# A change to a kernel

A Trainium2 kernel in raw Bass. Each change is traced through the code before it is run; then its result is given, and at the end why.

## The inputs

From the reference program:

~~~python
D_MODEL = 2048
BATCH = 1
SEQ = 256
DEPTH = 1
MIX_WIDTH = D_MODEL
HGRN_HEADS = 8
HGRN_KDIM = 128
HGRN_VDIM = MIX_WIDTH // 2 // HGRN_HEADS
HGRN_CHUNK = 64
ATTN_HEADS = 8
ATTN_HEAD_DIM = MIX_WIDTH // 2 // ATTN_HEADS
IDX_HEADS = 16
IDX_DIM = 64
DSA_TOPK = 256
DSA_QBLOCK = 64
N_MEM = 256
CROSS_HEADS = 4
CROSS_HEAD_DIM = 128
CROSS_WIDTH = CROSS_HEADS * CROSS_HEAD_DIM
D_FF = 4 * D_MODEL
EPS = 1e-6
HG_K = HGRN_HEADS * HGRN_KDIM
HG_V = HGRN_HEADS * HGRN_VDIM
ATT_W = ATTN_HEADS * ATTN_HEAD_DIM
SPLIT_SIZES = (HG_K, HG_K, HG_V, HG_V, ATT_W, ATT_W, ATT_W, IDX_HEADS * IDX_DIM, IDX_DIM, IDX_HEADS)
SPLIT_POINTS = tuple(int(p) for p in np.cumsum(SPLIT_SIZES)[:-1])
IN_WIDTH = int(sum(SPLIT_SIZES))
OUT_WIDTH = HG_V + ATT_W
DEPTH_2 = 2
MEM_LEN = 256
HEAD_DIM = 128
MIX_W = D_MODEL
MEM_HEADS = 4
MEM_W = MEM_HEADS * HEAD_DIM
POOL_W = MIX_W - MEM_W
POOL_WINDOWS = (2, 4, 8, 16)
POOL_GROUPS = len(POOL_WINDOWS)
POOL_GC = POOL_W // POOL_GROUPS
def setup_inputs(seed=0):
    out = dict(first_inputs(seed))
    for name, value in second_inputs(seed + 1).items():
        if name != "x":
            out[name + "_2"] = value
    return out
def setup_inputs(seed=0):
    import zlib
    import numpy as np
    out = dict(_drawn_inputs(seed))
    spreads = {}
    factors = {'hgrn_lb_logits': 8.0,
     'hgrn_onorm': 5.572,
     'attn_qnorm': 8.0,
     'attn_knorm': 8.0,
     'norm_cross': 8.0,
     'mem_norm': 8.0,
     'xq_norm': 8.0,
     'xk_norm': 8.0,
     'norm_mlp': 3.155,
     'norm_g_2': 2.871,
     'mem_norm_g_2': 8.0,
     'a_pool_scale_2': 4.517,
     'kv_norm_g_2': 8.0,
     'cmp_pe_2': 6.907}
    for name, (base, spread) in spreads.items():
        noise = np.random.default_rng([zlib.crc32(name.encode()), seed]).standard_normal(out[name].shape)
        drawn = base * np.exp(spread * noise) if base else spread * noise
        out[name] = __import__('jax').numpy.asarray(drawn.astype(out[name].dtype))
    for name, factor in factors.items():
        out[name] = (out[name] * factor).astype(out[name].dtype)
    return out
~~~

## The kernel

This version passes the check below. Parts that the changes do not touch are left out, as marked.

~~~python
from contextlib import ExitStack
import concourse.bass as bass
from concourse import mybir
F32 = mybir.dt.float32
I32 = mybir.dt.int32
F32R = mybir.dt.float32r
ALU = mybir.AluOpType
ACT = mybir.ActivationFunctionType
AX = mybir.AxisListType.X
P = 128
D = 2048
KT = D // P
T = 256
# ... lines 14 to 18 left out
RING = 4
CHUNK = 2048
UNITS = 4
# ... lines 22 to 26 left out
CMP_LEN, CMP_STRIDE = 32, 16
N_CMP = (T - CMP_LEN) // CMP_STRIDE + 1
# ... lines 29 to 39 left out
class Gemm:
    def __init__(self, b0, blocks, g0, groups, rows, width):
        self.b0, self.blocks, self.g0, self.groups, self.rows, self.width = b0, blocks, g0, groups, rows, width
        self.units = 8 * blocks // groups
    def made(self, n=0):
        return 8 * self.b0 + self.units * (n + 1)
# ... lines 46 to 48 left out
def plan_stream():
    order = [("hgrn_qf", 4, 4), ("hgrn_v", 2, 2), ("gate_q_k", 6, 6), ("idx_q", 2, 2), ("idx_tail", 1, 1, 4, 80),
# ... lines 51 to 53 left out
             *((f"{side}{part}", 4, 4) for part in range(4) for side in ("up", "down")),
             ("pool_qm", 1, 1), ("pool_zm", 1, 1), ("pool_in", 6, 6), ("pool_mix", 1, 4, 3, 384), ("out0", 4, 4),
             ("cmp_kv", 2, 2), ("sel_k", 1, 1), ("sel_v", 1, 1), ("win_k", 1, 1), ("win_v", 1, 1),
             ("cmp_hid_k", 1, 1, 8, 256), ("cmp_hid_v", 1, 1, 8, 256),
             ("nsa_gate", 1, 1, 4, 36), ("nsa_q", 3, 3), ("nsa_zq", 3, 3), ("nsa_qm", 1, 1), ("nsa_zm", 1, 1),
             ("out1", 4, 4)]
    plan, b, g = {}, 0, 0
    for name, blocks, groups, *shape in order:
        plan[name] = Gemm(b, blocks, g, groups, *(shape or (4, 512)))
        b += blocks
        g += groups
    return plan
def build_program(nc, a):
    PLAN = plan_stream()
    ctx = ExitStack()
    with ctx:
        def sb(name, shape, dt=F32):
            return ctx.enter_context(nc.sbuf_tensor(name, shape, dt))
        def sem(name):
            return ctx.enter_context(nc.semaphore(name))
# ... lines 74 to 80 stand in the diff
        ring = sb("ring", [P, RING, CHUNK])
        w_high = sb("w_high", [P, UNITS, CHUNK // 2], F32R)
        w_low = sb("w_low", [P, UNITS, CHUNK // 2], F32R)
        scratch = sb("scratch", [P, 6144])
        heads_scratch = sb("heads_scratch", [P, 3072])
        ident = sb("ident", [P, P])
        ones = sb("ones", [P, P])
        gains = sb("gains", [P, 2, P])
        pe_cols = sb("pe_cols", [P, 2, CMP_LEN])
# ... lines 90 to 105 left out
        bank = [ctx.enter_context(nc.psum_tensor(f"bank{i}", [P, 512], F32)) for i in range(8)]
        landed = [sem(f"landed{i}") for i in range(RING)]
        units_used = sem("units_used")
        high_ready = sem("high_ready")
        low_ready = sem("low_ready")
# ... lines 111 to 133 left out
        x_ready = sem("x_ready")
# ... lines 135 to 175 left out
        rope_angle = sem("rope_angle")
        rope_sin = sem("rope_sin")
        rope_swapped = sem("rope_swapped")
        rope_done = sem("rope_done")
# ... lines 180 to 191 stand in the diff
        h_turned = sem("h_turned")
        h_kept = sem("h_kept")
        final_gain_in = sem("final_gain_in")
        final_gained = sem("final_gained")
# ... lines 196 to 200 left out
        G_MIX, G_CROSS, G_MEM, G_MLP, G_2A, G_2B, G_M2A, G_M2B = (slice(16 * i, 16 * i + 16) for i in range(8))
        G_KV, G_FINAL = slice(0, 16), slice(16, 32)
        G_POOL, G_LB = slice(32, 44), slice(44, 60)
# ... lines 204 to 208 left out
        up_flat = heads_scratch[:, 1024:2048]
        up_rows = up_flat.rearrange("p (h n) -> p h n", h=TH)
        down_rows = proj[:, 32:48, :].rearrange("p a t -> p (a t)").rearrange("p (h n) -> p h n", h=TH)
        cross_v, mem_v0, sel_v, win_v, mem_v1 = (values_at(t) for t in (12, 52, 12, 20, 60))
# ... lines 213 to 219 left out
        probs = heads_scratch[:, 0:2048].rearrange("p (b h s) -> p b h s", b=DEEP, h=TH)
        probsT = heads_scratch[:, 2048:3072].rearrange("p (b n) -> p b n", b=2)
# ... lines 222 to 225 left out
        gate_rows = heads_scratch[0:36, 2560:2560 + T]
# ... lines 227 to 235 left out
        def hg_cum(hg):
            return pair_tile(56 + 2 * hg)
        HG_PER = len(LEVELS) + 1
        HG_STEPS = 4 * HG_PER
        hg_reset = scratch[:, 5504:6016]
        level_mask = scratch[:, 4096:4096 + len(LEVELS) * CHUNK_T].rearrange("p (n t) -> p n t", t=CHUNK_T)
        hg_diag = heads_scratch[:, 0:2048].rearrange("p (m t) -> p m t", t=P)
        hg_cross = heads_scratch[:, 2048:3072].rearrange("p (m t) -> p m t", t=P)
# ... lines 244 to 252 stand in the diff
        block = ctx.enter_context(nc.Block())
        norm_pairs = ([(24 + 2 * n, G_QN) for n in range(4)] + [(32 + 2 * n, G_KN) for n in range(4)]
                      + [pair for n in range(2) for pair in ((16 + 2 * n, G_XQ), (8 + 2 * n, G_XK))])
        MIX_PAIRS, CROSS_PAIRS = range(0, 8), range(8, 12)
        BATCH = 4
        def batches(pairs, units):
            starts = pairs[::BATCH]
            return [(n, side_by_side(part, BATCH + 1)) for n, part in zip(starts, side_by_side(units, len(starts)))]
        head_roots = heads_scratch[:, 0:BATCH * 512].rearrange("p (b n) -> p b n", b=BATCH)
# ... lines 262 to 266 left out
        CAUSAL, FULL, CMP = (P, T), (T, T), (N_CMP + 1, N_CMP + 1)
# ... lines 268 to 280 left out
        for h in range(12):
            kv = h // 3
            for branch in range(3):
                q = proj[:, 24 + h, :]
                gate = nsa_gates[:, :, 3 * h + branch]
                if branch == 0:
                    it = Item(q, kcmpT[:, kv * N_CMP:kv * N_CMP + N_CMP + 1], vcmp[:, kv, :], CMP, None,
                              mask=[cmp_mask[:, h_, :] for h_ in range(TH)], gate=gate, last=False)
                elif branch == 1:
                    it = Item(q, proj[:, 8 + kv, :], sel_v[:, :, kv * HD:kv * HD + HD], CAUSAL, None,
                              mask=causal_at, gate=gate, first=False, last=False)
                else:
                    it = Item(q, proj[:, 16 + kv, :], win_v[:, :, kv * HD:kv * HD + HD], CAUSAL, q,
# ... lines 294 to 296 left out
        for h in range(4):
            items.append(Item(proj[:, 48 + h, :], proj[:, 56 + h, :], mem_v1[:, :, h * HD:h * HD + HD],
                              FULL, proj[:, 48 + h, :]))
        MEM1 = range(52, 56)
# ... lines 301 to 307 stand in the diff
            total += n
        def hg_tiles(hg):
            return pair_tile(2 * hg), pair_tile(8 + 2 * hg)
        def pair_tile(n, step=2):
            return proj[:, n:n + step, :].rearrange("p a t -> p (a t)")
        def units_of(*names):
            return [(name, k) for name in names for k in range(8 * PLAN[name].blocks)]
# ... lines 315 to 324 left out
        LEAD_FROM = (0, 0, 0, 1, 2, 3, 4, 5, 6)
        EARLY_LEAD_FROM = tuple(range(9))
        FIRST_LEAD_FROM = (0, 1, 4, 5, 6, 7, 8, 9, 10)
        MLP_SUMS_AT = 9
# ... lines 329 to 334 stand in the diff
        ROPE_NEEDED = {NSA[0]: 6, NSA[1]: len(ROPE_TURNS)}
        HEADS_NORMED = {**{DSA[2 * n]: 5 + n for n in range(4)}, CROSS[0]: 10, CROSS[2]: 12}
        SILU_STEP = 46
        HGRN_OUT_STEPS, IDX_STEPS = 6, IDX_HEADS
# ... lines 339 to 352 left out
        NEW_OPERAND = {"nsa_gate": "nsa"}
        BESIDE_NSA = units_of("nsa_zq", "nsa_qm", "nsa_zm")
        @block.sync
        def _(sp):
# ... lines 357 to 359 left out
            sp.dma_start(tokens[:, :, 0:FIRST_COLS], x_rows[:, :, 0:FIRST_COLS]).then_inc(tokens_in, 16)
            def load_other_gains():
                row = 0
                for name, n, view in (("kv_norm_g_2", 16, "(r c) -> r c"), ("final_g_2", 16, "(r c) -> r c"),
# ... lines 364 to 367 left out
                    sp.dma_start(gain_rows[row:row + n, 1, :], rows).then_inc(gains_rest_in, 16)
                    row += n
                sp.dma_start(gain_rows[0:64, 2, :], a["cmp_pe_2"].rearrange("i l d -> (i l) d")).then_inc(gains_rest_in, 16)
            def stream(name, source):
                g = PLAN[name]
                def block_of(n, b, more):
# ... lines 374 to 380 stand in the diff
                            sp.dma_start(tokens[:, :, FIRST_COLS:D], x_rows[:, :, FIRST_COLS:D]).then_inc(tokens_rest_in, 16)
                        if g.b0 == 0 and isinstance(n, int) and n == 0 and j == 1:
                            load_other_gains()
                        if name == "cross_v" and j == 1:
                            load_second_memory()
                peel = g.blocks if g.blocks < 3 or name == "out0" else int(g.b0 == 0)
                for n in range(peel):
                    block_of(n, g.b0 + n, 0)
                if peel < g.blocks:
                    with sp.Fori(0, g.blocks - peel) as i:
                        block_of(i + peel, g.b0 + peel, i * 8)
# ... lines 392 to 401 left out
            def load_memory():
                sp.wait_ge(hg_done, 4)
                sp.dma_start(tokens, mem_rows).then_inc(tokens_in, 16)
# ... lines 405 to 408 left out
            def load_second_memory():
                sp.wait_ge(rows_turned, 16)
                sp.dma_start(tokens, mem2_rows).then_inc(tokens_in, 16)
# ... lines 412 to 422 left out
            for part in range(4):
                stream(f"up{part}", columns(w_up, part * FF_PART))
                stream(f"down{part}", columns(w_down[part * FF_PART:(part + 1) * FF_PART, :], 0))
            sp.wait_ge(norm_sums, 3)
            sp.dma_start(pos_i[:, :], a["positions_2"]).then_inc(misc_in, 16)
            sp.dma_start(cmp_w2[:, :, :, :], a["cmp_w2_2"].rearrange("i (k p) d -> p i k d", p=P)).then_inc(misc_in, 16)
# ... lines 429 to 442 left out
            stream("win_v", columns(w_kv, 2560))
            w1 = a["cmp_w1_2"].rearrange("i (l p) n -> p i l n", p=P)
            stream("cmp_hid_k", lambda n, j: w1[:, 0, 8 * j:8 * j + 8, :])
            stream("cmp_hid_v", lambda n, j: w1[:, 1, 8 * j:8 * j + 8, :])
            w_b = a["b_w_in_2"].rearrange("l k n -> (l k) n")
            w_b3 = w_b.rearrange("(k p) n -> p k n", p=P)
            stream("nsa_gate", lambda n, j: w_b3[:, 4 * j:4 * j + 4, 1536:1572])
# ... lines 450 to 453 left out
            sp.wait_ge(h_turned, 8)
            sp.wait_ge(x_ready, x_made["nsa"] + 4)
            sp.dma_start(final_gain, spread(a["final_g_2"].rearrange("(o n) -> o n", o=1), 0, P)).then_inc(final_gain_in, 16)
            stream("out1", columns(w_out2[D:2 * D, :], 0))
            out_rows = a["out"].rearrange("a (h p) n -> p (a h) n", p=P)
            for piece, h in ((0, 0), (0, 1), (1, 0)):
                cols = slice(1024 * piece, 1024 * piece + 1024)
                sp.wait_ge(final_rows[h], piece + 1)
                sp.dma_start(out_rows[:, h, cols], tokens[:, h, cols]).then_inc(out_stored, 16)
            sp.wait_ge(out_stored, 64)
        @block.gpsimd
        def _(pool):
# ... lines 466 to 473 left out
            then(pool.memset(ident[:, :], 0.0))
            select(ident[:, :], [[-1, P]], 0, 1, ALU.not_equal, 1.0)
# ... lines 476 to 482 left out
            select(cmp_mask[:, :, :], [[P, TH], [-CMP_STRIDE, 16]], 1 - CMP_LEN, 1, fill=HIDE)
            pool.memset(cmp_mask[:, :, N_CMP], HIDE / 8)
            pool.memset(kcmpT[:, 4 * N_CMP:64], 0.0)
# ... lines 486 to 495 left out
                select(v, [[2 * w, CHUNK_T // w], [0, w]], w - 1, -1)
            then(pool.memset(hg_reset, 1.0))
            v = hg_reset.rearrange("p (c t) -> p c t", t=CHUNK_T)
            pool.memset(v[:, :, 0], 0.0).then_inc(consts_ready, 1)
# ... lines 500 to 514 stand in the diff
                        pool.wait_ge(high_ready, 8 * b + u + 1 + more)
                        for k in range(pieces):
                            part = slice(k * n, k * n + n)
                            first = r0 * g.width + k * n
                            last = pool.tensor_tensor(w_low[:, u % UNITS, part], ring[:, u // 2, first:first + n],
                                                      w_high[:, u % UNITS, part], ALU.subtract)
                        last.then_inc(low_ready, 1)
                peel = g.blocks if g.blocks < 3 else int(g.b0 == 0)
                for n in range(peel):
                    block_of(g.b0 + n, 0)
                if peel < g.blocks:
                    with pool.Fori(0, g.blocks - peel) as i:
                        block_of(g.b0 + peel, i * 8, True)
# ... lines 528 to 530 left out
        def _(pe):
            def group_free(g, more=0):
                if g >= 2:
                    pe.wait_ge(evacuated, g - 1 + more)
            def parts(u, g):
                rows = g.unit(u)[1]
                return (w[:, u % UNITS, 0:rows * g.width].rearrange("p (k n) -> p k n", k=rows)
                        for w in (w_high, w_low))
            def accumulate(out, w, x, start, stop, tokens_first=False):
                (wh, wl), (xh, xl) = w, x
                for n, (a_, b_) in enumerate(((wh, xh), (wh, xl), (wl, xh))):
                    lhs, rhs = (b_, a_) if tokens_first else (a_, b_)
                    mm = pe.matmul(out, lhs, rhs, start=start and n == 0, stop=stop and n == 2,
                                   skip_group_check=True)
                return mm
            def features_unit(g, b, u, pair, x, first, of, more=0):
                pe.wait_ge(low_ready, 8 * b + u + 1 + more)
                wh, wl = parts(u, g)
                r0, rows = g.unit(u)
                for k in range(rows):
                    kt = first + r0 + k
                    for f in range(g.width // P):
                        cols = slice(f * P, f * P + P)
                        mm = accumulate(pair[f // 2][:, (f % 2) * T:(f % 2) * T + T],
                                        (wh[:, k, cols], wl[:, k, cols]), x(kt),
                                        start=(kt == 0 and f % 2 == 0), stop=(kt == of - 1))
                mm.then_inc(units_used, 1)
            def tokens_unit(g, b, u, pair, x, first, of, more=0):
                pe.wait_ge(low_ready, 8 * b + u + 1 + more)
                wh, wl = parts(u, g)
                r0, rows = g.unit(u)
                for k in range(rows):
                    kt = first + r0 + k
                    xh, xl = x(kt)
                    for h in range(TH):
                        t = slice(h * P, h * P + P)
                        mm = accumulate(pair[h][:, 0:g.width], (wh[:, k, :], wl[:, k, :]), (xh[:, t], xl[:, t]),
                                        start=(kt == 0), stop=(kt == of - 1), tokens_first=True)
                mm.then_inc(units_used, 1)
            def narrow_unit(g, b, u, pair, x, first, of):
                pe.wait_ge(low_ready, 8 * b + u + 1)
                wh, wl = parts(u, g)
                r0, rows = g.unit(u)
                for k in range(rows):
                    kt = first + r0 + k
                    mm = accumulate(pair[0][0:g.width, 0:T], (wh[:, k, :], wl[:, k, :]), x(kt),
                                    start=(kt == 0), stop=(kt == of - 1))
                mm.then_inc(units_used, 1)
            def pair_of(g):
                return bank[2 * (g % 2)], bank[2 * (g % 2) + 1]
            def product(name, unit, x, made=None, ready=x_ready, sums=None, begun=0, sums_at=6):
                g = PLAN[name]
                def block_of(n, more, more_groups, wait):
                    group_free(g.g0 + n, more_groups)
                    for u in range(8):
                        if sums and made is not None and 8 * n + u == sums_at:
                            sums()
                        if wait and u % 2 == 0:
                            pe.wait_ge(ready, made + u // 2 + 1)
# ... lines 590 to 601 left out
            pe.transpose(bank[4][:, 0:16], gain_rows[0:16, 0, :], ident[0:16, 0:16]).then_inc(gains_turned, 1)
# ... lines 603 to 688 left out
            def one_unit(name, k):
# ... lines 690 to 694 left out
                if name in NEW_OPERAND and n == 0 and u % 2 == 0:
                    pe.wait_ge(x_ready, x_made[NEW_OPERAND[name]] + u // 2 + 1)
# ... lines 697 to 742 left out
            def hgrn_step(s, more):
                pe.wait_ge(hg_operands, s + 1 + more)
                pe.wait_ge(hg_placed, 5 + max(s - 1, 0) + more)
# ... lines 746 to 850 left out
            for u in range(8):
                if u % 2 == 0:
                    pe.wait_ge(x_ready, x_made["cross"] + u // 2 + 1)
# ... lines 854 to 862 left out
            pe.wait_ge(x_ready, x_made["cross_y"] + 1)
# ... lines 864 to 881 left out
            def turn_down(j):
# ... lines 883 to 885 left out
                for f in range(4):
                    for h in range(TH):
                        col = (f % 2) * T + h * P
                        mm = pe.transpose(bank[5 + f // 2][:, col:col + P],
                                          down_rows[:, h, (4 * j + f) * P:(4 * j + f) * P + P], ident[:, :])
                mm.then_inc(down_turned, 1)
            for part in range(4):
                g = PLAN[f"up{part}"]
                for n in range(4):
                    group_free(g.g0 + n)
                    for u in range(8):
                        if part == 0 and n == 0 and u % 2 == 0:
                            pe.wait_ge(x_ready, x_made["mlp"] + u // 2 + 1)
                        if part == 0 and 8 * n + u == MLP_SUMS_AT:
                            norm_sum(columns=True)
                        tokens_unit(g, g.b0 + n, u, pair_of(g.g0 + n), operand, 4 * (u // 2), KT)
                        if n and u == TURN_AT:
                            turn_up(4 * part + n - 1)
                g = PLAN[f"down{part}"]
                for n in range(4):
                    group_free(g.g0 + n)
                    last = part == 3 and n == 3
                    for u in range(8):
                        if n == 0 and u % 2 == 0:
                            pe.wait_ge(hidden_ready, 4 * part + 1 + u // 2 + 1)
                        if last and u == 1:
                            add_down_rows(n, pair_of(g.g0 + n))
                        (features_unit if last else tokens_unit)(g, g.b0 + n, u, pair_of(g.g0 + n), hidden_tile,
                                                                 4 * (u // 2), KT)
                        if n == 0 and u == TURN_AT:
                            turn_up(4 * part + 3)
                        if part == 3 and n and u == TURN_AT:
                            turn_down(n - 1)
            product("pool_qm", features_unit, operand, made=x_made["pool"], sums=norm_sum)
# ... lines 920 to 924 left out
            for u in range(8):
                j = u // 2
                if u % 2 == 0:
                    group_free(g.g0 + j)
                    pe.wait_ge(x_ready, x_made["pooled"] + j + 1)
                features_unit(g, g.b0, u, pair_of(g.g0 + j),
                              lambda kt: (x_high[:, 3 * j + kt, :], x_low[:, 3 * j + kt, :]), 0, 3)
            product("out0", features_unit, lambda kt: operand(4 * GATED_FIRST[kt // 4] + kt % 4), made=x_made["pool_y"])
            product("cmp_kv", features_unit, operand, made=x_made["kv"], sums=lambda: norm_sum(columns=True))
            swaps = [0]
            def swap_halves(x, width):
# ... lines 936 to 938 left out
                pe.matmul(bank[5 + n % 2][0:ROT, 0:width], swap[:, :], x, start=True, stop=True)\
# ... lines 940 to 952 left out
            product("win_v", tokens_unit, operand)
            pe.wait_ge(evacuated, PLAN["win_v"].g0)
            for t in (16, 18):
                swap_halves(proj[0:ROT, t:t + 2, :], 2 * T)
# ... lines 957 to 973 stand in the diff
                pe.wait_ge(rope_done, 4)
                for c in range(2):
                    for m in range(2):
                        n = 64 * (2 * c + m)
                        mm = pe.transpose(bank[6][:, n:n + 4 * N_CMP], hid_rows[:, c, m * P:m * P + P],
                                          ident[0:4 * N_CMP, 0:4 * N_CMP])
                mm.then_inc(hid_turned, 1)
            def second_layer():
                pe.wait_ge(hid_act, 3)
                for m in range(2):
                    pe.matmul(bank[7][:, 0:4 * N_CMP], cmp_w2[:, 0, m, :], hidT[:, 0, m, :], start=(m == 0), stop=(m == 1))
                for kv in range(4):
                    for m in range(2):
                        mm = pe.matmul(bank[5][0:N_CMP, kv * P:kv * P + P],
                                       hidT[:, 1, m, kv * N_CMP:kv * N_CMP + N_CMP], cmp_w2[:, 1, m, :],
                                       start=(kv == 0 and m == 0), stop=(m == 1), skip_group_check=True)
                mm.then_inc(cmp_second, 1)
            def swap_compressed():
                pe.wait_ge(cmp_ready, 1)
                swap_halves(kcmpT[0:ROT, 0:4 * N_CMP], 4 * N_CMP)
# ... lines 994 to 996 left out
            def turn_gates():
                pe.wait_ge(evacuated, PLAN["nsa_gate"].g0 + 1)
                pe.wait_ge(norm_root, 5)
                for h in range(TH):
                    mm = pe.transpose(bank[4][:, 36 * h:36 * h + 36], gate_rows[:, h * P:h * P + P], ident[0:36, 0:36])
                mm.then_inc(gates_turned, 1)
            def turn_h(i):
# ... lines 1004 to 1007 left out
                for k in range(4):
                    mm = pe.transpose(bank[4][:, k * P:k * P + P], hT[:, 4 * (i // 2) + k, (i % 2) * P:(i % 2) * P + P],
                                      ident[:, :])
# ... lines 1011 to 1014 left out
            for n, (name, k) in enumerate(units_of("nsa_gate", "nsa_q") + BESIDE_NSA[:ROPED]):
# ... lines 1016 to 1018 left out
                if n in H_TURN_AFTER:
                    turn_h(H_TURN_AFTER.index(n))
            pe.wait_ge(h_kept, 8)
            attend(range(NSA[0], MEM1[-1] + 1), BESIDE_NSA[ROPED:-TRAIL], BESIDE_NSA[-TRAIL:])
            product("out1", tokens_unit, operand, made=x_made["nsa_y"])
        @block.scalar
        def _(act):
# ... lines 1026 to 1030 left out
            made = [0]
            gemm_of = {b: g for g in PLAN.values() for b in range(g.b0, g.b0 + g.blocks)}
            last_unit = 8 * len(gemm_of)
            def high_unit(g, b, u, more=0):
                r0, rows = g.unit(u)
# ... lines 1036 to 1042 stand in the diff
            def high(count):
                for k in range(made[0], min(made[0] + count, last_unit)):
                    high_unit(gemm_of[k // 8], k // 8, k % 8)
                made[0] += count
            def high_parts(name, root=None, but_last=False, sums_at=6, begun=0):
                g = PLAN[name]
                turns, first = g.blocks - 1, 4
                if begun:
                    high(8 - begun)
                    turns, first = g.blocks - 2, 12
                if root:
                    high(sums_at - 2 - TURN_UNITS)
                    root()
                    high(10 - sums_at)
                    turns, first = g.blocks - 2, 12
                if turns >= 2:
                    with act.Fori(0, turns) as i:
                        for u in range(first, first + 8):
                            high_unit(g, g.b0 + u // 8, u % 8, i * 8)
                    made[0] += 8 * turns
                else:
                    high(8 * max(turns, 0))
                if turns >= 0 and not but_last:
                    high(8)
# ... lines 1067 to 1074 left out
            def h_high_parts(slot, cols, t0, n):
                for t in range(t0, t0 + n):
                    last = act.activation(x_high[:, t, :], hT[:, t, :], ACT.Copy,
                                          scale=gains[:, slot, cols.start + t:cols.start + t + 1])
                last.then_inc(h_high, 1)
            def norm_turn(name, slot, cols, squares=scratch, freed=0, begun=0):
                g = PLAN[name]
                high_parts(name, but_last=True, begun=begun)
                for u in range(8):
# ... lines 1084 to 1086 left out
                    elif u == 0:
                        act.wait_ge(evacuated, g.g0 + 3)
                    if 0 <= u - freed < 6:
                        h_high_parts(slot, cols, 2 * (u - freed), 2)
# ... lines 1091 to 1095 left out
                h_high_parts(slot, cols, 12, 4)
# ... lines 1097 to 1106 left out
            def square_heads(last):
                for n in range(squared[0], last + 1):
                    if n >= 2:
                        act.wait_ge(head_sums, n - 1)
                    act.activation(head_sq[:, n % 2, :], pair_tile(norm_pairs[n][0]), ACT.Square).then_inc(head_squares, 1)
# ... lines 1112 to 1174 left out
            def keep_turned(n):
# ... lines 1176 to 1181 left out
                act.activation(probsT[0:r, n % 2, c], bank[6][0:r, c], ACT.Copy).then_inc(turned_kept, 1)
            def attend(which, units=()):
                first, end = which[0], which[-1] + 1
                for k, beside in enumerate(side_by_side(units, len(which) + LAG + 1)):
# ... lines 1186 to 1191 left out
                    if n == SILU_STEP:
                        act.wait_ge(evacuated, PLAN["nsa_qm"].g0)
                        for t in (36, 40, 44):
                            act.activation(pair_tile(t, 4), pair_tile(t, 4), ACT.Silu).then_inc(silu_ready, 1)
# ... lines 1196 to 1205 left out
            for c in range(4):
                act.wait_ge(rows_kept, 2 * c + 2)
                act.activation(pair_tile(16 + 4 * c, 4), flat_h(4 * c), ACT.Square).then_inc(norm_squares, 1)
# ... lines 1209 to 1214 left out
            for c in range(2):
                act.wait_ge(evacuated, c + 1)
                act.activation(hg_gates[:, c, :], pair_tile(4 * c, 4), ACT.Sigmoid).then_inc(hg_act, 1)
                high(1)
            for c in range(2):
                act.wait_ge(evacuated, c + 3)
                act.activation(pair_tile(8 + 4 * c, 4), pair_tile(8 + 4 * c, 4), ACT.Sigmoid).then_inc(hg_act, 1)
                high(4 - 2 * c)
            for c in range(2):
                act.wait_ge(hg_dve, c + 2)
                act.activation(hg_logf[:, c, :], pair_tile(8 + 4 * c, 4), ACT.Ln).then_inc(hg_act, 1)
# ... lines 1226 to 1233 left out
            for t in (16, 20):
                act.activation(pair_tile(t, 4), pair_tile(t, 4), ACT.Silu).then_inc(hg_act, 1)
# ... lines 1236 to 1246 left out
            for n, beside in enumerate(side_by_side(BESIDE_INDEX, HGRN_OUT_STEPS + IDX_STEPS)):
# ... lines 1248 to 1250 left out
                if n in HGRN_OUT_AT:
                    hgrn_square(HGRN_OUT_AT.index(n))
# ... lines 1253 to 1265 left out
            norm_turn("mix_out", 0, G_CROSS, pair_tile(16, 16))
# ... lines 1267 to 1275 left out
            high_parts("cross_out", but_last=True)
# ... lines 1277 to 1289 left out
            for part in range(4):
                high_parts(f"up{part}", None if part else lambda: root(columns=True), sums_at=MLP_SUMS_AT)
                if part < 3:
                    high_parts(f"down{part}")
            norm_turn("down3", 0, G_2A)
            high_parts("pool_qm", root)
            high_parts("pool_zm")
            attend(MEM0, BESIDE_MEM0)
            def silu_of(t, group):
                act.wait_ge(evacuated, group + 1)
                act.activation(pair_tile(t, 4), pair_tile(t, 4), ACT.Silu).then_inc(silu_ready, 1)
# ... lines 1301 to 1303 left out
            def high_split(t, x, n):
                act.activation(x_high[:, x:x + n, :].rearrange("p a t -> p (a t)"), pair_tile(t, n), ACT.Copy)\
                   .then_inc(split_high, 1)
            def high_pooled(n):
                act.wait_ge(units_used, 8 * (PLAN["pool_in"].b0 + 5) + (3 * n + 2) // 2 + 1)
# ... lines 1309 to 1315 left out
            act.wait_ge(units_used, PLAN["pool_in"].made(5))
            high_split(24, 12, 4)
            silu_of(20, PLAN["pool_in"].g0 + 5)
            high(6)
            for c in range(3):
                act.wait_ge(evacuated, PLAN["pool_mix"].g0 + c + 2)
                high_split(12 + 4 * c, 4 * c, 4)
# ... lines 1323 to 1355 stand in the diff
                           ACT.Copy).then_inc(hid_act, 1)
            high(1)
            act.wait_ge(gates_turned, 1)
            act.activation(nsa_gates[:, :, :].rearrange("p h n -> p (h n)"), bank[4][:, 0:36 * TH], ACT.Sigmoid)\
               .then_inc(silu_ready, 1)
            done = 14
            for i, n in enumerate(H_TURN_AFTER):
# ... lines 1363 to 1365 left out
                act.activation(tokens[:, i % 2, (i // 2) * 512:(i // 2) * 512 + 512], bank[4][:, :], ACT.Copy)\
# ... lines 1367 to 1370 left out
            def high_y(c):
                act.wait_ge(y_gated, c + 1)
                act.wait_ge(units_used, 8 * PLAN["nsa_zm"].b0 + 2 * c + 2)
                act.activation(x_high[:, 4 * c:4 * c + 4, :].rearrange("p a t -> p (a t)"), pair_tile(NSA_Y[c][0], 4), ACT.Copy)\
# ... lines 1375 to 1380 left out
            act.activation(pair_tile(52, 4), pair_tile(52, 4), ACT.Silu).then_inc(silu_ready, 1)
# ... lines 1382 to 1401 left out
            act.activation(tokens[:, 1, 0:1024], tokens[:, 1, 0:1024], ACT.Copy, scale=final_scale[:, 1:2])\
               .then_inc(final_rows[1], 1)
            act.activation(tokens[:, 1, 1024:1536], tokens[:, 1, 1024:1536], ACT.Copy, scale=final_scale[:, 1:2])
            act.activation(tokens[:, 1, 1536:D], final_last[:, 1, :], ACT.Copy, scale=final_scale[:, 1:2])\
# ... lines 1406 to 1410 left out
        def _(dve):
# ... lines 1412 to 1416 left out
            def read_out(g, q, i, put):
                n = g.g0 + q
                dve.wait_ge(units_used, i * (2 * g.units) + g.made(q))
# ... lines 1420 to 1460 left out
            def residual_group(name, j):
                g = PLAN[name]
                dve.wait_ge(units_used, g.made(j))
# ... lines 1464 to 1467 left out
            def residual(name):
                g = PLAN[name]
                dve.wait_ge(evacuated, g.g0)
                with dve.Fori(0, 2) as i:
                    for q in range(2):
                        n = g.g0 + q
                        dve.wait_ge(units_used, i * (2 * g.units) + g.made(q))
# ... lines 1475 to 1483 left out
            def split_tile_group(t, c, n):
                split(pair_tile(t, n), flat(x_high, n * c, n), flat(x_low, n * c, n)).then_inc(x_ready, 1)
# ... lines 1486 to 1508 left out
            def residual_and_operand(name, slot, cols, squares=scratch, begun=0):
# ... lines 1510 to 1513 left out
                for p in range(6):
                    last = h_low_parts(slot, cols, 2 * p, 2)
                    if p % 2:
                        last.then_inc(x_ready, 1)
                residual_group(name, 3)
                fold_three(squares)
                h_low_parts(slot, cols, 12, 4).then_inc(x_ready, 1)
# ... lines 1521 to 1537 left out
            def operand_rows(name, cols, keep_h=False, after={}):
                for n in range(KT // 2):
# ... lines 1540 to 1550 left out
                    if n % 2:
                        dve.wait_ge(rows_kept, turned[0])
                        dve.sem_inc(x_ready, 1)
# ... lines 1554 to 1565 left out
            def heads(pairs, units, places, between=(), late=None):
                parts = side_by_side(between, len(pairs))
# ... lines 1568 to 1624 left out
            def other_gains():
# ... lines 1626 to 1636 left out
                dve.tensor_tensor(lower[:, 8:16], lb0, lb1, ALU.subtract).then_inc(hg_dve, 1)
            def first_low(u):
                dve.wait_ge(high_ready, u + 1)
                dve.tensor_tensor(w_low[:, u, :], ring[:, 0, 1024 * u:1024 * u + 1024], w_high[:, u, :], ALU.subtract)\
                   .then_inc(low_ready, 1)
# ... lines 1642 to 1697 left out
            for step in range(HG_STEPS):
# ... lines 1699 to 1703 left out
                if s < len(LEVELS):
# ... lines 1705 to 1712 left out
                    dve.tensor_tensor(dec[:, :, 0, :], mid, cum[:, :, 0, :], ALU.subtract).then_inc(hg_exp, 1)
# ... lines 1714 to 1746 left out
            dve.wait_ge(units_used, g.made())
# ... lines 1748 to 1754 left out
            def hgrn_output(m):
# ... lines 1756 to 1762 left out
                dve.tensor_tensor(pair_tile(16 + 2 * m), hg_tmp, pair_tile(16 + 2 * m), ALU.mult).then_inc(hg_done, 1)
# ... lines 1764 to 1810 left out
            for c in range(4):
                if c == 2:
                    read_out_ended(BESIDE_DSA[-TRAIL:], places)
                dve.wait_ge(units_used, 8 * PLAN["mem_v0"].b0 + 2 * c + 2)
# ... lines 1815 to 1821 left out
            dve.wait_ge(units_used, 8 * PLAN["mem_v1"].b0 + CROSS_Y // 2 + 2)
            split(pair_tile(28, 4), flat(x_high, CROSS_Y, 4), flat(x_low, CROSS_Y, 4)).then_inc(x_ready, 1)
# ... lines 1824 to 1828 left out
            h_low_parts(0, G_MLP, 0, 4).then_inc(x_ready, 1)
            residual_group("cross_out", 2)
            h_low_parts(0, G_MLP, 4, 4).then_inc(x_ready, 1)
            residual_group("cross_out", 3)
            h_low_parts(0, G_MLP, 8, 4).then_inc(x_ready, 1)
            fold_three(scratch)
            h_low_parts(0, G_MLP, 12, 4).then_inc(x_ready, 1)
            fold_last(scratch)
            scale_known()
            dve.sem_inc(hidden_ready, 1)
            for part in range(4):
                g = PLAN[f"up{part}"]
                for q in range(4):
                    n = 4 * part + q
                    dve.wait_ge(hidden_ready, n + 1)
                    dve.wait_ge(units_used, g.made(q))
# ... lines 1845 to 1853 left out
                    high, low = (hidden[:, c, 4 * q:4 * q + 4, :].rearrange("p a t -> p (a t)") for c in range(2))
# ... lines 1855 to 1864 left out
                elif part < 3:
                    dve.wait_ge(evacuated, PLAN[f"down{part}"].g0)
# ... lines 1867 to 1887 left out
            def window(n):
# ... lines 1889 to 1898 left out
                then(dve.tensor_tensor(proj[:, 32 + 3 * n:35 + 3 * n, :], src, u, ALU.subtract))
# ... lines 1900 to 1904 left out
            then(dve.tensor_tensor(pair_tile(24, 4), pair_tile(24, 4), pair_tile(28, 4), ALU.mult))
# ... lines 1906 to 1911 left out
            dve.sem_inc(windows_done, 1)
            def low_split(t, x, n):
                splits[0] += 1
                dve.wait_ge(split_high, splits[0])
                dve.tensor_tensor(flat(x_low, x, n), pair_tile(t, n), flat(x_high, x, n), ALU.subtract).then_inc(x_ready, 1)
# ... lines 1917 to 1921 left out
            for j in range(4):
                g = PLAN["pool_mix"].g0 + j
                dve.wait_ge(silu_ready, 2 + (3 * j + 2) // 4)
                dve.wait_ge(units_used, PLAN["pool_mix"].made(j))
# ... lines 1926 to 1936 left out
            def rotate(n):
                x, tiles_, t_from = ROPE_TURNS[n]
                if t_from is None:
# ... lines 1940 to 1942 left out
                else:
                    c, s = (spread(y[:, t_from:T:CMP_STRIDE].rearrange("p (m t) -> p m t", m=1), 1, 4)
                            for y in (rope_c, rope_s))
                    view = lambda y: y[0:ROT, 0:4 * N_CMP].rearrange("p (m t) -> p m t", m=4)
# ... lines 1947 to 1954 left out
            def rope_angles():
# ... lines 1956 to 1961 left out
                then(dve.tensor_scalar(turns, turns, 12582912.0, None, ALU.subtract))
                for part in TWO_PI_PARTS:
                    then(dve.scalar_tensor_tensor(out=ang, in0=turns, scalar=-part, in1=ang, op0=ALU.mult, op1=ALU.add))
                then(dve.tensor_scalar(ang, ang, 3.1415925, -3.1415925, ALU.min, ALU.max))
                then(dve.tensor_scalar(turns, ang, -1.0, None, ALU.mult))
# ... lines 1967 to 1992 stand in the diff
            dve.wait_ge(misc_in, 32)
            dve.tensor_copy(rstd[0:1, 0, 0:T], pos_i[:, :]).then_inc(rope_pos, 1)
            scale_known()
# ... lines 1996 to 2005 stand in the diff
            for n in range(2):
                rotate(n)
            keep("win_k", scaled_keys(16))
            for p in range(8):
# ... lines 2010 to 2027 stand in the diff
            dve.tensor_tensor(gate_rows, bank[2 * (g.g0 % 2)][0:36, 0:T], scale_rows_[0:36, :], ALU.mult)\
               .then_inc(evacuated, 1)
            dve.wait_ge(cmp_second, 1)
            dve.tensor_copy(vcmp[0:N_CMP, :, :].rearrange("p m d -> p (m d)"), bank[5][0:N_CMP, :])
            dve.tensor_scalar(kcmpT[:, 0:4 * N_CMP], bank[7][:, 0:4 * N_CMP], -ATT_SCALE, None,
# ... lines 2033 to 2044 left out
            def gate_y(c):
                t, z = NSA_Y[c]
                dve.wait_ge(silu_ready, 6 + c)
                dve.tensor_tensor(pair_tile(t, 4), pair_tile(t, 4), pair_tile(z, 4), ALU.mult).then_inc(y_gated, 1)
            def low_y(c):
                dve.wait_ge(y_high, c + 1)
                dve.tensor_tensor(flat(x_low, 4 * c, 4), pair_tile(NSA_Y[c][0], 4), flat(x_high, 4 * c, 4), ALU.subtract)\
                   .then_inc(x_ready, 1)
# ... lines 2053 to 2066 left out
            for j in range(4):
                g, cols = PLAN["out1"], slice(512 * j, 512 * j + 512)
                if j < 3:
                    read_out(g, j, 0,
                             lambda n, c, b: dve.tensor_tensor(tokens[:, c, cols], b[:, :], tokens[:, c, cols], ALU.add))
                    dve.wait_ge(evacuated, g.g0 + j + 1)
                else:
                    dve.wait_ge(units_used, g.made(j))
                    for h in range(TH):
                        dve.tensor_tensor(tokens[:, h, cols], pair_rows(g.g0 + j)[h][:, :], tokens[:, h, cols], ALU.add)\
# ... lines 2077 to 2080 left out
                for h in range(TH):
                    dst = tokens[:, h, cols] if j < 3 else final_last[:, h, :]
                    last = dve.tensor_tensor(dst, tokens[:, h, cols], final_gain[:, cols], ALU.mult)
# ... lines 2084 to 2114 left out
~~~

## The check

Each version is built for the chip and then run in the instruction-level simulator with its race detector on. The run must end, and the outputs must be finite and agree with the reference within bounds. A version can fail by a data race, a semaphore race, a deadlock, NaN or inf, wrong values, a read of memory that it has not written, or a refusal by the build. The simulator fills memory that was never written with NaN and refuses most reads of bytes that still belong to an earlier tile. The race detector takes semaphore waits and drains, with what follows from them, as order. Queue order serves between TensorE's matmuls and transposes, except in the row-tile case below; on another engine it does not order a compute instruction's write after an earlier compute instruction's read, whatever the distance. It also counts as data races, when nothing orders them, two engines on one PSUM bank and 32-partition quadrant, reads included; two matmuls from different row tiles of one tiling mode into one bank and quadrant; and two Pool instructions in which different Q7 cores both read or both write the same 16 partitions, the cores being counted from each operand's start partition. A wait on an engine's compute instruction covers its earlier compute instructions. Most reads of SBUF or PSUM bytes last written under another tensor's name are refused, padding included.

## Change 1, to the kernel above

~~~diff
--- before.py
+++ after.py
@@ -74,7 +74,6 @@
         proj_at = (nc.sbuf_base + 31) // 32 * 32
         proj = sb("proj", [P, 64, T])
         hidden = nc.alloc_sbuf_tensor_at("hidden", [P, 2, KT, T], F32R, offset=proj_at)
-        block_parts = nc.alloc_sbuf_tensor_at("block_parts", [P, 2, 2, 2048], F32R, offset=proj_at + 24 * T * 4)
         hT = sb("hT", [P, KT, T])
         x_high = sb("x_high", [P, KT, T], F32R)
         x_low = sb("x_low", [P, KT, T], F32R)
@@ -180,12 +179,10 @@
         split_high = sem("split_high")
         windows_done = sem("windows_done")
         blocks_built = sem("blocks_built")
-        blocks_high = sem("blocks_high")
         y_gated = sem("y_gated")
         y_high = sem("y_high")
         final_added = sem("final_added")
         hid_act = sem("hid_act")
-        hid_low = sem("hid_low")
         hid_turned = sem("hid_turned")
         cmp_second = sem("cmp_second")
         cmp_ready = sem("cmp_ready")
@@ -244,9 +241,8 @@
         hidT = scratch[:, 4608:4608 + 16 * N_CMP].rearrange("p (c m n) -> p c m n", c=2, m=2)
         hid_rows = heads_scratch[0:4 * N_CMP, 2048:2560].rearrange("p (c n) -> p c n", c=2)
         n_blocks = CMP_LEN * 4 * N_CMP
-        blocks = heads_scratch[:, 0:n_blocks].rearrange("p (l n) -> p l n", l=CMP_LEN)
-        def zpe(c, part):
-            return block_parts[:, c, part, :]
+        def blocks(c):
+            return pair_tile(24 + 16 * c, 8)[:, 0:n_blocks].rearrange("p (l n) -> p l n", l=CMP_LEN)
         ROPE_TURNS = ([(proj[0:ROT, t:t + 2, :], 2, None) for t in (8, 10, 16, 18)]
                       + [(kcmpT[0:ROT, 0:4 * N_CMP].rearrange("p (m t) -> p m t", m=4), 4, CMP_LEN - 1)]
                       + [(proj[0:ROT, t:t + 2, :], 2, None) for t in range(24, 36, 2)])
@@ -301,7 +297,7 @@
         outs_before = [sum(it.last for it in items[:n]) for n in range(len(items) + 1)]
         operands, x_made = [("mix", 4), ("cross_mem", 4), ("mem0", 4), ("mix_y", 4), ("cross", 4),
                             ("mem1", 4), ("cross_y", 1), ("mlp", 4), ("pool", 4), ("pooled", 4), ("pool_y", 4), ("kv", 4),
-                            ("blocks", 2), ("nsa", 4), ("nsa_y", 4)], {}
+                            ("nsa", 4), ("nsa_y", 4)], {}
         total = 0
         for name, n in operands:
             x_made[name] = total
@@ -329,6 +325,7 @@
         TURN_AT = 2
         ROPED = 2
         HID = ("cmp_hid_k", "cmp_hid_v")
+        FROM_RING = ("cmp_hid_v", "nsa_gate")
         NSA_Y = ((24, 36), (28, 40), (32, 44), (48, 52))
         H_TURN_AFTER = (11, 13, 14, 16, 18, 20, 21, 22)
         IDX_SQUARE_STEP, IDX_ROOT_STEP = 10, 14
@@ -374,7 +371,10 @@
                     for j in range(4):
                         need = 8 * b + 2 * j - 2 * RING + 2
                         if need > 0:
-                            sp.wait_ge(low_ready, need + more)
+                            if name in FROM_RING:
+                                sp.wait_ge(units_used, need)
+                            else:
+                                sp.wait_ge(low_ready, need + more)
                         dst = ring[:, j, 0:g.rows * g.width].rearrange("p (k n) -> p k n", k=g.rows)
                         sp.dma_start(dst, source(n, j)).then_inc(landed[j], 16)
                         if g.b0 == 0 and isinstance(n, int) and n == 0 and j == 0:
@@ -500,15 +500,14 @@
             def low_parts(name):
                 g = PLAN[name]
                 pieces = 4 if name in BESIDE_CHAINS else 2
+                if name in HID:
+                    pool.wait_ge(low_ready, 8 * g.b0)
+                    pool.sem_inc(low_ready, 8)
+                    return
                 def block_of(b, more, more_blocks=False):
                     for u in range(8):
                         r0, rows = g.unit(u)
                         n = rows * g.width // pieces
-                        if name in HID and u % 2:
-                            pool.wait_ge(hid_low, 4 * HID.index(name) + u // 2 + 1)
-                            pool.wait_ge(low_ready, 8 * b + u)
-                            pool.sem_inc(low_ready, 1)
-                            continue
                         if 8 * b + u < FIRST_LOW and g.b0 == 0 and not more_blocks:
                             pool.wait_ge(low_ready, u + 1)
                             continue
@@ -957,17 +956,16 @@
             for c, name in enumerate(HID):
                 g = PLAN[name]
                 group_free(g.g0)
-                pe.wait_ge(x_ready, x_made["blocks"] + c + 1)
-                hid = bank[2 * (g.g0 % 2)][:, 0:g.width]
+                pe.wait_ge(blocks_built, c + 1)
+                hid = bank[2 * (g.g0 % 2)][0:4 * N_CMP, 0:g.width]
                 for u in range(8):
-                    pe.wait_ge(low_ready, 8 * g.b0 + u + 1)
-                    wh, wl = parts(u, g)
+                    if u % 2 == 0:
+                        pe.wait_ge(landed[u // 2], 16 * (g.b0 + 1))
                     for k in range(4):
                         l = 4 * u + k
-                        cols = slice(4 * N_CMP * l, 4 * N_CMP * l + P)
-                        xh, xl = (zpe(c, part)[:, cols] for part in range(2))
-                        mm = accumulate(hid, (wh[:, k, :], wl[:, k, :]), (xh, xl), start=(l == 0),
-                                        stop=(l == CMP_LEN - 1), tokens_first=True)
+                        at = (l % 8) * g.width
+                        mm = pe.matmul(hid, blocks(c)[:, l, :], ring[:, u // 2, at:at + g.width], start=(l == 0),
+                                       stop=(l == CMP_LEN - 1))
                     mm.then_inc(units_used, 1)
             def turn_hidden():
                 pe.wait_ge(hid_act, 2)
@@ -1036,7 +1034,9 @@
                 n = rows * g.width
                 if u % 2 == 0:
                     act.wait_ge(landed[u // 2], 16 * (b + 1) + 2 * more)
-                if 8 * b + u >= UNITS:
+                if g is PLAN["nsa_gate"] and u < UNITS:
+                    act.wait_ge(units_used, PLAN["win_v"].made())
+                elif 8 * b + u >= UNITS:
                     act.wait_ge(units_used, 8 * b + u + 1 - UNITS + more)
                 act.activation(w_high[:, u % UNITS, 0:n], ring[:, u // 2, r0 * g.width:r0 * g.width + n], ACT.Copy)\
                    .then_inc(high_ready, 1)
@@ -1323,33 +1323,26 @@
                 high(2)
             norm_turn("out0", 1, G_KV, freed=2, begun=4)
             high_parts("cmp_kv", lambda: root(columns=True))
-            for c in range(2):
-                for part in range(2):
-                    act.activation(zpe(c, part)[:, n_blocks:n_blocks + P - 4 * N_CMP], ident[:, 0:P - 4 * N_CMP], ACT.Copy)
-            def high_blocks(c):
-                act.wait_ge(blocks_built, c + 1)
-                act.activation(zpe(c, 0)[:, 0:n_blocks].rearrange("p (l n) -> p l n", l=CMP_LEN), blocks, ACT.Copy)\
-                   .then_inc(blocks_high, 1)
-            high(6)
-            high_blocks(0)
-            high(2)
+            high(8)
             act.wait_ge(rope_angle, 1)
             act.activation(rope_s[:, :], rope_s[:, :], ACT.Sin).then_inc(rope_sin, 1)
             act.activation(rope_c[:, :], rope_c[:, :], ACT.Sin, scale=-1.0, bias=eps_col[0:ROT, 1:2]).then_inc(rope_sin, 1)
-            high(6)
-            high_blocks(1)
-            high(2)
+            high(8)
             high_parts("win_k")
             for u in range(8):
                 high(1)
                 h_high_parts(0, G_2B, 2 * u, 2)
+            act.wait_ge(high_ready, made[0])
+            act.sem_inc(high_ready, 16)
+            made[0] += 16
             for c, name in enumerate(HID):
-                high_parts(name)
+                if c:
+                    high(UNITS)
                 g = PLAN[name].g0
                 act.wait_ge(units_used, PLAN[name].made())
                 act.activation(hid_rows[:, c, :], bank[2 * (g % 2)][0:4 * N_CMP, 0:PLAN[name].width], ACT.Silu)\
                    .then_inc(hid_act, 1)
-            high(9)
+            high(9 - UNITS)
             act.wait_ge(hid_turned, 1)
             act.activation(hidT.rearrange("p c m n -> p (c m) n"),
                            bank[6][:, 0:256].rearrange("p (a n) -> p a n", a=4)[:, :, 0:4 * N_CMP],
@@ -1967,26 +1960,15 @@
                 dve.tensor_tensor(turns, turns, ang, ALU.max).then_inc(rope_angle, 1)
             def build_blocks(c):
                 dve.wait_ge(evacuated, PLAN["cmp_kv"].g0 + c + 1)
-                if c:
-                    dve.wait_ge(x_ready, x_made["blocks"] + 1)
                 for kv in range(4):
                     z = proj[:, 4 * c + kv, :].rearrange("p (m r) -> p r m", r=CMP_STRIDE)
                     for half in range(2):
                         l = slice(CMP_STRIDE * half, CMP_STRIDE * half + CMP_STRIDE)
-                        last = dve.tensor_tensor(blocks[:, l, kv * N_CMP:kv * N_CMP + N_CMP],
+                        last = dve.tensor_tensor(blocks(c)[:, l, kv * N_CMP:kv * N_CMP + N_CMP],
                                                  z[:, :, half:half + N_CMP],
                                                  spread(pe_cols[:, c, l].rearrange("p (l n) -> p l n", n=1), 2, N_CMP),
                                                  ALU.add)
                 last.then_inc(blocks_built, 1)
-            def low_blocks(c):
-                dve.wait_ge(blocks_high, c + 1)
-                high, low = (zpe(c, part)[:, 0:n_blocks].rearrange("p (l n) -> p l n", l=CMP_LEN) for part in range(2))
-                dve.tensor_tensor(low, blocks, high, ALU.subtract).then_inc(x_ready, 1)
-            def hidden_low(c, u):
-                b = 8 * PLAN[HID[c]].b0 + u
-                dve.wait_ge(high_ready, b + 1)
-                dve.tensor_tensor(w_low[:, u % UNITS, :], ring[:, u // 2, CHUNK // 2:CHUNK], w_high[:, u % UNITS, :],
-                                  ALU.subtract).then_inc(hid_low, 1)
             def hidden_read(c):
                 dve.wait_ge(hid_act, c + 1)
                 dve.sem_inc(evacuated, 1)
@@ -1996,10 +1978,8 @@
             keep("cmp_kv", scaled_tiles(0))
             rope_angles()
             build_blocks(0)
-            low_blocks(0)
             keep("sel_k", scaled_keys(8))
             build_blocks(1)
-            low_blocks(1)
             keep("sel_v", scaled_rows(sel_v))
             dve.wait_ge(evacuated, PLAN["sel_v"].g0 + 1)
             dve.wait_ge(rope_sin, 2)
@@ -2010,18 +1990,10 @@
                 last = h_low_parts(0, G_2B, 2 * p, 2)
                 if p % 2:
                     last.then_inc(x_ready, 1)
-                if p > 5:
-                    hidden_low(0, 2 * (p - 6) + 1)
             keep("win_v", scaled_rows(win_v))
-            for u in (5, 7):
-                hidden_low(0, u)
-            for u in (1, 3):
-                hidden_low(1, u)
-            hidden_read(0)
-            for u in (5, 7):
-                hidden_low(1, u)
             for n in (2, 3):
                 rotate(n)
+            hidden_read(0)
             hidden_read(1)
             g = PLAN["nsa_gate"]
             dve.wait_ge(units_used, g.made())
~~~

### Trace

1. Hunks in order.
 - Allocation: `block_parts` (an F32R alias of `proj` tiles 24 to 55) goes.
 - Semaphores: `blocks_high` and `hid_low` go.
 - `blocks(c)` becomes `pair_tile(24 + 16 * c, 8)[:, 0:n_blocks]` in `proj`; `zpe` goes.
 - `x_made` loses `("blocks", 2)`; `FROM_RING` is added.
 - Sync: ring reuse waits on `units_used` for `cmp_hid_v` and `nsa_gate`.
 - Pool: for `HID`, `low_ready` gets a bulk +8.
 - PE: plain fp32 matmuls of `blocks(c)` against `ring`, with `landed` and `blocks_built` waits.
 - ACT `high_unit`: a special wait for `nsa_gate` with `u < UNITS`.
 - ACT sequence: block copies go, `sem_inc(high_ready, 16)`, `high(UNITS)` at c=1, `high(9 - UNITS)`.
 - DVE: the low parts and waits on `x_ready` "blocks" go; `hidden_read(0)` moves after the rotates.

2. Shapes. `N_CMP` = 224//16+1 = 15, so 4*N_CMP = 60 and `n_blocks` = 32*60 = 1920. `pair_tile(24, 8)` is 8*256 = 2048 columns, and c=1 takes tiles 40 to 47. The bytes are written and read under the name `proj`, which closes the naming question the alias used to raise.

3. PE operands. The stationary operand is [128, 60] F32, the moving one [128, 256] F32 and the output [60, 256] in one bank. For u=0, l = 0..3 reads slot 0 at 0..768; u=1 reads it at 1024..1792; u=7, l = 28..31 reads slot 3 at 1024..1792. The source `w1[:, 0, 8 * j:8 * j + 8, :]` puts l = 8j..8j+7 in slot j, so the indices agree. `start` only at l=0 and `stop` at l=31 form one group. The wait `landed[u // 2] >= 16 * (g.b0 + 1)` covers the DMA.

4. `x_ready`: two increments are dropped (`low_blocks` twice) and two counts leave `operands`, so "nsa" and "nsa_y" shift together. Consistent.

5. Could the bulk +8 on `low_ready` satisfy an earlier wait? Sync's `cmp_hid_k` waits reach at most 8b+6-6 = 8b, and Pool adds only after `wait_ge(low_ready, 8 * g.b0)`. No lower wait can be met by it.

6. Where does `made[0]` stand when ACT reaches `sem_inc(high_ready, 16)`? Write wv, hk, hv, ng for the block numbers of win_v, cmp_hid_k, cmp_hid_v and nsa_gate. In `high_parts` the loop runs `first, first + 8` with first = 4, then `high(8)`: a product starts at 8*b0+4 and ends at 8*(b0+blocks)+4, so ACT runs four units ahead. The calls down0, down1 and down2 use this `Fori` directly, which fixes the offset there.

7. Does the offset still hold at win_v? The loop is `high(1)` then `h_high_parts(0, G_2B, 2 * u, 2)`, which overwrites `x_high` tiles 2u and 2u+1. The body of `h_high_parts` has no wait. The win_v product (512 columns, two rows per unit) reads those tiles in unit u. The only order is `high_unit`'s `wait_ge(units_used, 8 * b + u + 1 - UNITS)`. With `made` = 8*wv+4+u this waits for 8*wv+u+1, exactly win_v's unit u. With `made` = 8*wv+u it would wait for only 8*wv+u-3 and race in code that passes. `operand` is not printed, but the `x_high` and `x_low` names fit.

8. A second check: the earlier code reached 8*ng+4 after both HID products, then `high(9)` and `high(1)`, giving 8*ng+14, which matches `done = 14`. Starting from 8*hk would give 10. The offset of four stands, and the diff leaves the preceding counts alone (6+2+6+2 against 8+8).

9. The trips after the change. In the win_v loop, u=0..3 makes win_v units 4..7; u=4..7 makes cmp_hid_k units 0..3, copying `ring` slots 0 and 1 into `w_high`. Then `made` = 8*hk+4. `sem_inc(high_ready, 16)` sets both counts to 8*ng+4.

10. So who makes nsa_gate units 0..3? At c=1 `high(UNITS)` runs k = 8*ng+4..8*ng+7, units 4 to 7, and `high(9 - UNITS)` continues at 8*ng+8. The branch `g is PLAN["nsa_gate"] and u < UNITS` is never taken. Units 0..3 are never copied, and `w_high` slots 0..3 still hold cmp_hid_k weights.

11. What follows on Pool? Its unit 0 of nsa_gate waits `high_ready >= 8*ng+1`, already met by the bulk increment. Pool then reads `ring[:, 0, ...]`. Its only order after the landing came through ACT's `landed` wait, which never ran for these units. ACT's bulk increment follows only the win_v and cmp_hid_k copies, while cmp_hid_v's and nsa_gate's DMAs into slot 0 are still to come after PE units. Pool's read and those DMA writes are unordered.

12. The other direction: nsa_gate's DMA waits only `wait_ge(units_used, need)`, and PE's HID units do not wait for Pool. Nothing places Pool's read before that write either.

13. The same gap with ACT. ACT's copies of cmp_hid_k units 0..3 read `ring` slots 0 and 1. cmp_hid_v's DMA into slot 0 waits `units_used >= 8*hv-6` = 8*hk+2, made by PE units that wait on `landed`, `blocks_built` and `evacuated`, not on `high_ready`. The old wait on `low_ready` had carried the order through ACT's copy. This is a second unordered pair.

14. Could a hang come before? At c=1, nsa_gate unit 4 waits for nsa_gate unit 0 to be used before ACT issues the second Silu. PE's unit 0 needs `low_ready`, which is met, and probably the evacuation of cmp_hid_k, which `hidden_read(0)` gives. Whether `turn_hidden` precedes those units is in left-out lines, so no hang can be claimed.

15. Remaining: `hidden_read(0)` after rotates 2 and 3 depends on swaps PE issues before the HID loop, so no cycle shows. Compute semaphores commonly step by 1; the Trainium skill does not say a sequencer increment of 8 or 16 is refused.

16. Weighing. The unordered ring accesses of steps 11 to 13 are missing order on every schedule and are met before any output. Wrong gates from step 10 would show only at the end, and the hang is unproven. The forecast is a data race on `ring` between DMA writes and engine reads.

Verdict before the run: it fails with a data race (chance of passing: 7 in 100).

### Result

The version failed with a data race.

~~~text
RaceCondition: Single-core race (core 0)
WRITE(ring) without proper synchronization with prior op READ(ring) which is Activation instruction #980, but this WRITE is only synchronized with Activation instructions through #977. The current op is SDMA packets on HWDGE queue of SP (qSPDynamicHW) engines 0,1,2,3,4,5,6,7,8,9,10,11,12,13,14,15 (#340 on engine 0).
Prior Instruction I-19113 : ACT Activation wait:S[units_used]>=637 out=[dt.float32r@w_high_set:[[4096, 128], [1, 1024]]] in=[dt.float32@ring_set:[[8192, 128], [1, 1024]], 0, 1, 0] func=ActivationFunctionType.Copy  update:S[high_ready]++1
Current Instruction I-817 :  SP DMACopy wait:S[units_used]>=642 out=[dt.float32@ring_set:[[8192, 128], [256, 8], [1, 256]]] in=[dt.float32@in_cmp_w1_2_set+1048576:[[256, 128], [32768, 8], [1, 256]]] queue=qSPDynamicHW mode=Copy oob_is_err=True cce_op=AluOpType.bypass single_packet=False ant_dge_precooked=True  update:S[landed0]+=16
~~~

## Trying a fix

Step 13's pair: Activation #980 waits for 637, so it copies unit 640, `cmp_hid_k`'s first; the slot 0 DMA waits for 642. The repair must drop those four unused copies, keep the `x_high` waits, and make the `nsa_gate` units that step 10 misses.

~~~diff
--- before.py
+++ after.py
@@ -1331,5 +1331,8 @@
             high_parts("win_k")
             for u in range(8):
-                high(1)
+                if u < UNITS:
+                    high(1)
+                else:
+                    act.wait_ge(units_used, 8 * PLAN["win_v"].b0 + u + 1)
                 h_high_parts(0, G_2B, 2 * u, 2)
             act.wait_ge(high_ready, made[0])
@@ -1343,5 +1346,5 @@
                 act.activation(hid_rows[:, c, :], bank[2 * (g % 2)][0:4 * N_CMP, 0:PLAN[name].width], ACT.Silu)\
                    .then_inc(hid_act, 1)
-            high(9 - UNITS)
+            high(9)
             act.wait_ge(hid_turned, 1)
             act.activation(hidT.rearrange("p c m n -> p (c m) n"),
~~~

Only PE now reads `ring` for the two hidden products, so the `units_used` waits cover reuse. The bulk increment lands on 8*ng; `high(UNITS)` makes gate units 0 to 3, and 4+9+1 reaches `done = 14`. The new waits keep the order that guarded `x_high`. What remains is left-out code, and `hidden_read(0)`, whose increment of `evacuated` must follow `win_v`'s, likely through the rotations' waits. Passing is more likely than not. Chance of passing: 77 in 100.

The patched version passed the check.

The run confirms that dropping the four copies and restoring the count clears the reported race; on a chip the patched version was not run. "unused" holds for the hidden products only: `nsa_gate` units 0 to 3 would have met those copies in `w_high`. The patch cures the fault and keeps the rest of the change. Neither hunk was tested alone, and `hidden_read(0)` still rests on left-out waits.

## Why change 1 failed

The rule, from the message: a DMA's write into a buffer must be ordered, by waits or drains, after each earlier read of it by a compute engine, whichever engine that is. Before the change SP waited on `low_ready`, which Pool raised behind `high_ready`, and so behind ACT's copy.

On a chip (not run) the raced bytes go to copies that no HID matmul reads, but the same miscount lets Pool form `nsa_gate`'s `w_low` before its data lands: harm.

The trace in hindsight. Step 13 decided it; steps 6 to 9 gave the lead of four that puts ACT there. Step 16's "Wrong gates from step 10" is unproven: Pool forms `w_low` as `ring` minus `w_high`, which largely offsets a stale `w_high`; the firmer source is step 11's early Pool read. The message does not show steps 10 to 12; the patched version removes their ground, since `high(UNITS)` then makes `nsa_gate` units 0..3. Step 15's rotate order caused no deadlock there. Step 14's hang rested on left-out lines and stays open, since in the patched version `high(UNITS)` makes other units.

To carry over. When a ring's reuse wait moves from one consumer's semaphore to another's, list every engine still reading the slot, including copies made ahead of their product, and check that the new count follows each read.
